# A change to a kernel

A Trainium2 kernel in Tile. Each change is traced through the code before it is run; then its result is given, and at the end why.

## The inputs

From the reference program:

~~~python
D_MODEL = 1024
BATCH = 1
SEQ = 256
DEPTH = 1
CHUNK = 64
HEAD_DIM = 64
FOX_HEADS = 8
HGRN_HEADS = 8
FOX_WIDTH = FOX_HEADS * HEAD_DIM
HGRN_WIDTH = HGRN_HEADS * HEAD_DIM
N_BRANCHES = 2
Q_BLOCK = 128
N_EXPERTS = 16
N_GROUPS = 4
EXPERTS_PER_GROUP = N_EXPERTS // N_GROUPS
TOP_K = 2
D_EXPERT = D_MODEL
MOE_BLOCK = 512
LN_EPS = 1e-5
RMS_EPS = 1e-6
MASK_VALUE = -1e30
ALPHA = (2 * DEPTH) ** 0.25
BETA = (8 * DEPTH) ** -0.25
IN_SIZES = (FOX_WIDTH, FOX_WIDTH, FOX_WIDTH, FOX_HEADS, HGRN_WIDTH, HGRN_WIDTH, HGRN_WIDTH, HGRN_WIDTH, N_BRANCHES * D_MODEL)
N_IN = sum(IN_SIZES)
VALUE_SLOTS = (2, 6)
FOX_F_SLOT = 3
kernel_name = 'hybrid_fox_hgrn2_grouped_moe_deepnorm'
_drawn_inputs = setup_inputs
def setup_inputs(seed: int = 0) -> dict:
    key = jax.random.key(seed)
    ks = jax.random.split(key, 24)
    nrm = jax.random.normal
    f32 = jnp.float32
    col_scale = jnp.concatenate([jnp.full((s,), BETA if i in VALUE_SLOTS else 1.0, f32) for i, s in enumerate(IN_SIZES)])
    fox_f_off = sum(IN_SIZES[:FOX_F_SLOT])
    b_in = 0.02 * nrm(ks[4], (DEPTH, N_IN), f32)
    b_in = b_in.at[:, fox_f_off:fox_f_off + FOX_HEADS].add(jnp.linspace(1.0, 4.0, FOX_HEADS))
    return {
        'x': nrm(ks[0], (BATCH, SEQ, D_MODEL), f32),
        'ln_in_g': 1.0 + 0.02 * nrm(ks[1], (D_MODEL,), f32),
        'ln_in_b': 0.02 * nrm(ks[2], (D_MODEL,), f32),
        'w_in': nrm(ks[3], (DEPTH, D_MODEL, N_IN), f32) * D_MODEL ** -0.5 * col_scale,
        'b_in': b_in,
        'w_fox_branch': nrm(ks[5], (DEPTH, FOX_WIDTH, D_MODEL), f32) * FOX_WIDTH ** -0.5 * BETA,
        'hgrn_lb_logits': 0.1 * nrm(ks[6], (DEPTH, HGRN_WIDTH), f32),
        'hgrn_norm_g': 1.0 + 0.02 * nrm(ks[7], (DEPTH, HGRN_WIDTH), f32),
        'w_hgrn_branch': nrm(ks[8], (DEPTH, HGRN_WIDTH, D_MODEL), f32) * HGRN_WIDTH ** -0.5 * BETA,
        'w_mix_out': nrm(ks[9], (DEPTH, D_MODEL, D_MODEL), f32) * D_MODEL ** -0.5 * BETA,
        'b_mix_out': 0.02 * nrm(ks[10], (DEPTH, D_MODEL), f32),
        'ln1_g': 1.0 + 0.02 * nrm(ks[11], (DEPTH, D_MODEL), f32),
        'ln1_b': 0.02 * nrm(ks[12], (DEPTH, D_MODEL), f32),
        'router_w': nrm(ks[13], (D_MODEL, N_EXPERTS), f32) * D_MODEL ** -0.5,
        'router_b': 0.01 * nrm(ks[14], (N_EXPERTS,), f32),
        'expert_w1': nrm(ks[15], (DEPTH, N_EXPERTS, D_MODEL, D_EXPERT), f32) * D_MODEL ** -0.5,
        'expert_w3': nrm(ks[16], (DEPTH, N_EXPERTS, D_MODEL, D_EXPERT), f32) * D_MODEL ** -0.5 * BETA,
        'expert_w2': nrm(ks[17], (DEPTH, N_EXPERTS, D_EXPERT, D_MODEL), f32) * D_EXPERT ** -0.5 * BETA,
        'ln2_g': 1.0 + 0.02 * nrm(ks[18], (DEPTH, D_MODEL), f32),
        'ln2_b': 0.02 * nrm(ks[19], (DEPTH, D_MODEL), f32),
    }
def setup_inputs(seed=0):
    import zlib
    import numpy as np
    out = dict(_drawn_inputs(seed))
    spreads = {}
    factors = {'hgrn_norm_g': 22.971,
     'ln2_g': 24.3,
     'ln2_b': 23.848,
     'b_mix_out': 2.724,
     'router_b': 2.692}
    for name, (base, spread) in spreads.items():
        noise = np.random.default_rng([zlib.crc32(name.encode()), seed]).standard_normal(out[name].shape)
        drawn = base * np.exp(spread * noise) if base else spread * noise
        out[name] = __import__('jax').numpy.asarray(drawn.astype(out[name].dtype))
    for name, factor in factors.items():
        out[name] = (out[name] * factor).astype(out[name].dtype)
    return out
~~~

## The kernel

This version passes the check below. Parts that the changes do not touch are left out, as marked.

~~~python
from contextlib import ExitStack
import numpy as np
import concourse.bass as bass
import concourse.tile as tile
from concourse import mybir
from concourse._compat import with_exitstack
F32 = mybir.dt.float32
F32R = mybir.dt.float32r
I32 = mybir.dt.int32
AF = mybir.ActivationFunctionType
OP = mybir.AluOpType
AX = mybir.AxisListType.X
ET = mybir.EngineType
PSUM = bass.MemoryType.PSUM
T, D, NE, S = 256, 1024, 16, 64
# ... lines 16 to 22 left out
for _name, _w in (("ing", 8), ("inb", 8), ("id", 128), ("bhf", 4), ("bhq", 4), ("bq", 4), ("bk", 4), ("bg", 16),
                  ("lb", 4), ("g1", 8), ("b1", 8), ("wff", 64), ("wr", 128), ("u", 256),
# ... lines 25 to 36 left out
def trunk(ctx: ExitStack, tc: tile.TileContext, x, cst_d, rows_d, wf, we, lvl_d, out):
    nc = tc.nc
    V, A, G, PE = nc.vector, nc.scalar, nc.gpsimd, nc.tensor
    def pool(name, bufs=1, **kw):
# ... lines 41 to 45 left out
    const = ctx.enter_context(tc.tile_pool(name="const", bufs=1))
    X = ctx.enter_context(tc.tile_pool(name="x", bufs=1))
    HI = ctx.enter_context(tc.tile_pool(name="hi", bufs=4))
    ring = ctx.enter_context(tc.tile_pool(name="ring", bufs=5))
    GP = tc.alloc_tile_pool(name="gp", bufs=1)
    P2 = tc.alloc_tile_pool(name="p2", bufs=1)
    P1 = tc.alloc_tile_pool(name="p1", bufs=4, side="right")
    PB = tc.alloc_tile_pool(name="pb", bufs=1, side="right")
    ps = ctx.enter_context(tc.tile_pool(name="ps", bufs=1, space=PSUM))
    ctx.enter_context(tc.manual_schedule(engines={ET.PE, ET.Activation, ET.DVE, ET.Pool}))
    def bank(tag, shape, name=None):
        return ps.tile(shape, F32, name=name or tag, tag=tag, bufs={"g": 4, "s": 2, "o": 2}[tag])
    xraw = X.tile([128, 2, D], F32, name="raw")
# ... lines 59 to 81 left out
    def C(name):
        a, b = _C[name]
        return cst[:, a:b]
# ... lines 85 to 87 left out
    ident, U, iota = C("id"), C("u"), C("io")
    tri = U[:, 0:128]
    ones_c = U[:, 128:256]
    eps_in = const.tile([128, 2], F32, name="eps")
    sm = const.tile([128, 96], F32, name="sm")
    hst = [P2.tile([128, 384], F32, name=f"hst{i}") for i in range(2)]
    V.memset(hst[0], 0.0)
    V.memset(eps_in[:, 0:1], LN_EPS)
    V.memset(eps_in[:, 1:2], RMS_EPS)
    G.memset(hst[1], 0.0)
    A.activation(sm[:, 90:91], eps_in[:, 0:1], AF.Exp)
    wp = bank("s", [128, 384])
    def warm(n, w):
        for _ in range(n):
            PE.matmul(wp[:, 0:w], hst[0][:, 0:128], hst[0][:, 0:w], start=True, stop=True)
    warm(11, 128)
    def mvs(tt):
        return sm[:, 48 + 2 * tt:50 + 2 * tt]
    def stats(tt, c, src, n=256):
        V.bn_stats(sm[:, 24 * tt + 6 * c:24 * tt + 6 * c + 6], src)
    def ln_scale(tt, n):
        mv = mvs(tt)
        V.bn_aggr(mv, sm[:, 24 * tt:24 * tt + 6 * n])
        A.activation(mv[:, 1:2], mv[:, 1:2], AF.Sqrt, bias=eps_in[:, 0:1])
        V.reciprocal(mv[:, 1:2], mv[:, 1:2])
        return mv
# ... lines 114 to 118 left out
    def prep(u):
# ... lines 120 to 122 left out
        hi = HI.tile([128, 512], F32R, name="hi", tag="hi")
        lo = HI.tile([128, 512], F32R, name="lo", tag="lo")
        if u in (28, 30):
            V.tensor_copy(hi, src)
        else:
            A.copy(hi, src)
        (G if on_pool(u) else V).tensor_sub(lo, src, hi.bitcast(F32))
        split[u] = hi, lo
# ... lines 131 to 133 left out
    def mm(u, tts=(0, 1)):
        i, c = u // 8, u % 8
        hi, lo = split[u]
        rh, rl = operands[i]()
        if KIND[i] == "tm":
            for tt in tts:
                if c == 0:
                    tmp[tt] = ([(bank("g", [128, 256]), 0), (bank("o", [128, 256]), 256)] if i == 14 and tt == 1
                               else [(bank("g", [128, 512]), 0)])
                t = slice(tt * 128, (tt + 1) * 128)
                for p, a in tmp[tt]:
                    b = a + 512 // len(tmp[tt])
                    PE.matmul(p, rh[:, c, t], hi[:, a:b], start=c == 0, stop=False, skip_group_check=True)
                    PE.matmul(p, rh[:, c, t], lo[:, a:b], start=False, stop=False, skip_group_check=True)
                    PE.matmul(p, rl[:, c, t], hi[:, a:b], start=False, stop=c == 7, skip_group_check=True)
                if c == 7:
                    done.append((i, tt, [p for p, _ in tmp[tt]]))
# ... lines 151 to 153 left out
        if k0 == 0:
            tmp["p"] = bank("g", [128, T])
        p = tmp["p"]
        for kk in range(4):
            k, w = k0 + kk, slice(kk * 128, (kk + 1) * 128)
            PE.matmul(p, hi[:, w], rh[:, k, :], start=k == 0, stop=False)
            PE.matmul(p, hi[:, w], rl[:, k, :], start=False, stop=False)
            PE.matmul(p, lo[:, w], rh[:, k, :], start=False, stop=k == nk - 1)
        if k0 + 4 == nk:
            done.append((i, c // 2 if nk == 8 else c, p))
# ... lines 164 to 168 left out
    def x_norm(tt, h):
        mv = mvs(tt)
        c = slice(h * 512, (h + 1) * 512)
        V.tensor_scalar(xraw[:, tt, c], xraw[:, tt, c], mv[:, 0:1], mv[:, 1:2], op0=OP.subtract, op1=OP.mult)
    xq = {}
    def x_turn(tt, j):
        p = bank("gggo"[j] if tt == 0 else "gsog"[j], [128, 2, 128])
        for i in range(2):
            k = 2 * j + i
            PE.transpose(p[:, i, :], xraw[:, tt, k * 128:(k + 1) * 128], ident)
        xq[tt, j] = p
    def x_affine(tt, j):
# ... lines 181 to 184 left out
        for i in range(2):
            k = slice(2 * j + i, 2 * j + i + 1)
            if j % 2 == 0:
                V.tensor_scalar(xt[:, i, :], p[:, i, :], C("ing")[:, k], C("inb")[:, k], op0=OP.mult, op1=OP.add)
            else:
                A.activation(xt[:, i, :], p[:, i, :], AF.Identity, bias=C("inb")[:, k], scale=C("ing")[:, k])
# ... lines 191 to 193 left out
    def x_lo(tt, j):
        at = slice(2 * j, 2 * j + 2), slice(tt * 128, (tt + 1) * 128)
        (G if j == 3 or (tt, j) == (1, 1) else V).tensor_sub(xl[:, at[0], at[1]], xq[tt, j], xh[:, at[0], at[1]].bitcast(F32))
# ... lines 197 to 202 left out
    ln_scale(0, 2)
# ... lines 204 to 220 left out
    V.bn_aggr(mvs(1), sm[:, 24:36])
# ... lines 222 to 224 left out
    A.activation(mvs(1)[:, 1:2], mvs(1)[:, 1:2], AF.Sqrt, bias=eps_in[:, 0:1])
    V.reciprocal(mvs(1)[:, 1:2], mvs(1)[:, 1:2])
# ... lines 227 to 258 left out
    resid = [lambda: (G.tensor_scalar(bA, bA, ALPHA, 0.0, op0=OP.mult, op1=OP.add),
                      G.tensor_scalar(gA, gA, ALPHA, 0.0, op0=OP.mult, op1=OP.add)),
             lambda: G.tensor_add(bA, bA, bM)]
    for tt in range(2):
        resid.append(lambda tt=tt: G.tensor_mul(xraw[:, tt, :], xraw[:, tt, :], gA))
        resid.append(lambda tt=tt: G.tensor_add(xraw[:, tt, :], xraw[:, tt, :], bA))
# ... lines 265 to 267 left out
    e0, e1 = lbt[:, 12:16], lbt[:, 16:20]
# ... lines 269 to 271 left out
    def small():
        V.tensor_tensor(e0, C("lb"), C("lb"), op=OP.subtract)
        A.activation(e0, e0, AF.Exp)
        V.reciprocal(e1, e0)
        V.tensor_mul(e0, e0, e1)
        V.tensor_tensor(lb, e0, e0, op=OP.subtract)
        V.tensor_scalar(omlb, lb, -1.0, 1.0, op0=OP.mult, op1=OP.add)
        V.tensor_scalar(nbhf, C("bhf"), -1.0, None, op0=OP.mult)
    def small2():
        wff3 = C("wff").rearrange("p (k c) -> p k c", c=8)
# ... lines 282 to 288 left out
    def p4(dt=F32, shape=(128, 4, T)):
        return P1.tile(list(shape), dt, name="p4", tag="p4")
# ... lines 291 to 297 left out
    late = {}
# ... lines 299 to 302 left out
    def ev_hf(b, p):
        A.activation(lf[:, b, :], p, AF.Sigmoid, bias=C("bhf")[:, b:b + 1])
        A.activation(hk[:, b, :], p, AF.Sigmoid, bias=nbhf[:, b:b + 1], scale=-1.0)
        V.tensor_scalar(lf[:, b, :], lf[:, b, :], omlb[:, b:b + 1], lb[:, b:b + 1], op0=OP.mult, op1=OP.add)
        V.tensor_scalar(hk[:, b, :], hk[:, b, :], omlb[:, b:b + 1], None, op0=OP.mult)
    def ev_hq(b, p):
        A.activation(hqt[:, b, :], p, AF.Sigmoid, bias=C("bhq")[:, b:b + 1])
        V.scalar_tensor_tensor(hqt[:, b, :], p, C("bhq")[:, b:b + 1], hqt[:, b, :], op0=OP.add, op1=OP.mult)
    def ev_hg(tt, p):
        if tt == 0:
            late["hgs"] = GP.tile([128, 2, 512], F32, name="hgs", tag="a")
        V.tensor_add(late["hgs"][:, tt, :], p[0], RB("bhg"))
    def hg_gate(tt):
        h = late["hgs"]
        s = P2.tile([128, 512], F32, name="sg", tag="st", bufs=4)
        A.activation(s, h[:, tt, :], AF.Sigmoid)
        G.tensor_mul(h[:, tt, :], h[:, tt, :], RB("ng"))
        G.tensor_mul(h[:, tt, :], h[:, tt, :], s)
    def ev_q(b, p):
        V.tensor_scalar(qT[:, b, :], p, C("bq")[:, b:b + 1], -0.125, op0=OP.add, op1=OP.mult)
    def ev_k(b, p):
        A.activation(kT[:, b, :], p, AF.Identity, bias=C("bk")[:, b:b + 1])
# ... lines 325 to 331 left out
    def hgrn_general(oh):
        lv = [P2.tile([128, 3, 128], F32, name="lv", tag="st", bufs=4) for _ in range(2)]
        for i in range(2):
            G.dma_start(lv[i], lvl_d[:, 3 * i:3 * i + 3, :])
        for j in range(4):
            B = P2.tile([128, T], F32, name="B", tag="b", bufs=2)
            V.tensor_tensor_scan(B, rst, lf[:, j, :], 0.0, OP.mult, OP.add)
# ... lines 339 to 341 left out
            def scores(q, k, put):
                for hh in range(2):
                    r = slice(64 * hh, 64 * hh + 64)
                    p = bank("s", [128, 256])
# ... lines 346 to 355 left out
            scores(hqt[:, j, :], hk[:, j, :], masked(ident))
            for i in range(6):
# ... lines 358 to 367 left out
                A.activation(k, k, AF.Exp, scale=-1.0)
# ... lines 369 to 385 left out
            V.tensor_scalar(q[:, 192:256], B[:, 192:256], Bc[:, 2, 63:64], None, op0=OP.add)
            V.tensor_copy(q[:, 128:192], B[:, 128:192])
            V.tensor_scalar(k[:, 0:64], dd[:, 0:64], Bc[:, 1, 63:64], None, op0=OP.add)
# ... lines 389 to 393 left out
            for hh in range(2):
                r = slice(64 * hh, 64 * hh + 64)
                st = sts[hh]
                p = bank("s", [128, 128])
# ... lines 398 to 409 left out
    def h_exps(j):
# ... lines 411 to 415 left out
        V.tensor_tensor_scan(B, rst, lf[:, j, :], 0.0, OP.mult, OP.add)
# ... lines 417 to 422 left out
        A.activation(kp, Dd, AF.Exp, scale=-1.0)
        V.tensor_add(ex[:, 0:2], r[:, 0:3:2], r[:, 1:4:2])
        V.scalar_tensor_tensor(ex[:, 2:6:3], r[:, 1:3], 2.0, r[:, 0:4:3], op0=OP.mult, op1=OP.add)
# ... lines 426 to 439 left out
    def h_scores(h):
# ... lines 441 to 443 left out
        p = bank("s", [128, 384])
# ... lines 445 to 455 left out
    def h_out(h):
        if h == 0:
            H["o"] = [bank("o", [128, 512]) for _ in range(2)]
# ... lines 459 to 465 left out
    def h_range2():
        H["pr"] = bank("g", [1, 128])
        PE.transpose(H["pr"], hrg[:, 32:33], ident)
# ... lines 469 to 475 left out
    def h_square(tt):
        H["q", tt] = sq = P2.tile([128, 512], F32, name="sq", tag="st", bufs=4)
        A.copy(sq, H["o"][tt])
        G.tensor_mul(sq, sq, sq)
    def h_sum(tt):
        V.tensor_reduce(rms[:, 8 * tt:8 * tt + 8], H["q", tt].rearrange("p (h d) -> p h d", d=64), AX, OP.add)
    def h_rms():
        A.activation(rms, rms, AF.Sqrt, bias=eps_in[:, 1:2], scale=1.0 / 64)
        V.reciprocal(rms, rms)
    def h_norm(tt):
# ... lines 486 to 488 left out
        G.tensor_mul(ot, ot, late["hgs"][:, tt, :])
    def feat_pe(ot):
        p = bank("g", [128, 4, 128])
        for j in range(4):
            PE.transpose(p[:, j, :], ot[:, j * 128:(j + 1) * 128], ident)
# ... lines 494 to 503 left out
    def f_proj():
        pf = bank("g", [16, T])
# ... lines 506 to 512 left out
    def f_turn():
        F["p"] = bank("g", [128, 2, 16])
        for tt in range(2):
            PE.transpose(F["p"][:, tt, :], F["ffs"][:, tt * 128:(tt + 1) * 128], ident[0:16, 0:16])
    def f_log():
        p = F["p"]
        f0 = f[:, 0, :].rearrange("p (a b) -> p a b", b=8)
        V.tensor_tensor(f0, p[:, :, 0:8], RB("bff")[:, None, :].to_broadcast([128, 2, 8]), op=OP.add)
        V.tensor_tensor(f0, f0, p[:, :, 8:16], op=OP.add)
# ... lines 522 to 530 left out
    def f_sum(j):
        pF = bank("g", [128, 2, 2, 128])
# ... lines 533 to 541 left out
    def f_mask(j):
        pF = F.pop(("F", j))
        nf = late["P3"].tile([128, 2, 3, 128], F32, name="nf", bufs=2)
        mk = C("mk")[:, None, :].to_broadcast([128, 2, 128])
        V.tensor_tensor(nf[:, :, 0, :], pF[:, :, 0, :], mk, op=OP.add)
        V.tensor_tensor(nf[:, :, 2, :], pF[:, :, 1, :], mk, op=OP.add)
        A.copy(nf[:, :, 1, :], pF[:, :, 0, :])
        F["n", j] = nf
    def f_scores(h):
        j, hh = h // 2, h % 2
        r = slice(64 * hh, 64 * hh + 64)
        p = bank("s", [128, 384])
# ... lines 554 to 556 left out
    def f_soft(h):
        p = F.pop(("s", h))
        nfh = F["n", h // 2][:, h % 2].rearrange("p b s -> p (b s)")
        L = late["P3"].tile([128, 384], F32, name="L", bufs=3)
        for tt, c in ((0, slice(0, 128)), (1, slice(128, 384))):
            i = slice(8 * tt + h, 8 * tt + h + 1)
            V.tensor_tensor_reduce(L[:, c], p[:, c], nfh[:, c], 1.0, 3e38, OP.add, OP.min, mn[:, i])
            A.activation(L[:, c], L[:, c], AF.Exp, bias=mn[:, i], scale=-1.0, accum_out=sums[:, i])
        F["L", h] = L
    def f_flip(h):
        L = F.pop(("L", h))
        pt = bank("s", [128, 384])
        for i in range(3):
            PE.transpose(pt[:, i * 128:(i + 1) * 128], L[:, i * 128:(i + 1) * 128], ident)
        F["t", h] = pt
    def f_probs(h):
        pts = late["P3"].tile([128, 384], F32, name="pts", bufs=2)
        A.copy(pts, F.pop(("t", h)))
        F["P", h] = pts
    def f_out(h):
        if h == 0:
            F["o"] = [bank("o", [128, 512]) for _ in range(2)]
        of, pts = F["o"], F.pop(("P", h))
# ... lines 580 to 583 left out
    def f_norm():
        V.reciprocal(rs, sums)
        for tt in range(2):
            ot = late["P3"].tile([128, 512], F32, name="ot", bufs=2)
# ... lines 588 to 591 left out
    def ev_gate(n):
        def ev(b, p):
            i = 4 * n + b
            A.activation(late["gates"][:, i, :], p, AF.Sigmoid if i >= NID else AF.Identity, bias=C("bg")[:, i:i + 1])
        return ev
    NID = 10
    def gate_bulk(a, b):
        g = late["gates"][:, a:b, :]
        A.activation(g, g, AF.Sigmoid)
    def ev_fox(b, p):
        V.tensor_mul(late["gates"][:, b, :], p, late["gates"][:, b, :])
    def ev_hgrn(b, p):
        g = late["gates"]
        V.tensor_mul(g[:, 8 + b, :], p, g[:, 8 + b, :])
        G.tensor_add(g[:, b, :], g[:, b, :], g[:, 8 + b, :])
    def mix_split(b):
        g, mh, ml = late["gates"][:, b:b + 2, :], late["mh"][:, b:b + 2, :], late["ml"][:, b:b + 2, :]
        A.copy(mh, g)
        V.tensor_sub(ml, g, mh.bitcast(F32))
    rT = {}
    def mix_add(half, tt, ps):
        for i, p in enumerate(ps):
            w = 512 // len(ps)
            c = slice(half * 512 + i * w, half * 512 + (i + 1) * w)
            V.tensor_add(xraw[:, tt, c], xraw[:, tt, c], p)
        for i in range(2):
# ... lines 618 to 624 stand in the diff
                PE.transpose(q[:, i, :], xraw[:, tt, k * 128:(k + 1) * 128], ident)
        return q
    def mix_copy(tt, q, n=1):
        for a in range(n):
            c = slice(4 // n * a, 4 // n * (a + 1))
            A.copy(rT[tt][:, c, :], q[:, c, :])
    wg = const.tile([128, 8, 16], F32, name="wg")
    cb = const.tile([128, 16], F32, name="cb")
    cm = const.tile([128, 16], F32, name="cm")
    W = {}
    def w_scale():
        wr3 = C("wr").rearrange("p (k e) -> p k e", e=16)
        W["t"] = t = late["P3"].tile([128, 8, 16], F32, name="wt")
        W["s"] = s = late["P3"].tile([128, 2, 16], F32, name="ws")
        V.tensor_tensor(wg, wr3, C("g1")[:, :, None].to_broadcast([128, 8, 16]), op=OP.mult)
        V.tensor_tensor(t, wr3, C("b1")[:, :, None].to_broadcast([128, 8, 16]), op=OP.mult)
        for i, v in enumerate((wg, t)):
            V.tensor_reduce(s[:, i, :], v.rearrange("p k e -> p e k"), AX, OP.add)
    def w_sums():
        W["p"] = bank("g", [128, 32])
        PE.matmul(W["p"], ones_c, W["s"].rearrange("p i e -> p (i e)"), start=True, stop=True)
    def w_centre():
        p = W["p"].rearrange("p (i e) -> p i e", e=16)
        V.tensor_add(cb, p[:, 1, :], C("br"))
        V.tensor_scalar(cm, p[:, 0, :], 1.0 / D, None, op0=OP.mult)
        V.tensor_tensor(wg, wg, cm[:, None, :].to_broadcast([128, 8, 16]), op=OP.subtract)
    evac.update({0: ev_hv, 1: ev_hf, 2: ev_hq, 3: ev_hg, 4: ev_q, 5: ev_k, 6: ev_v, 11: ev_fox, 12: ev_hgrn,
                 13: lambda tt, p: mix_add(0, tt, p)})
    for n in range(4):
        evac[7 + n] = ev_gate(n)
    operands[11] = lambda: (oF["h"], oF["l"])
    operands[12] = lambda: (oH["h"], oH["l"])
    operands[13] = operands[14] = lambda: (late["mh"], late["ml"])
    exl = {}
    order = []
    for e in range(0, NE, 2):
        order += [(e, m) for m in range(4)] + [(e + 1, m) for m in range(4)]
        order += [(e, 4), (e + 1, 4), (e, 5), (e + 1, 5)] if e < LAST else [(e, 4), (e, 5), (e + 1, 4), (e + 1, 5)]
    nxt = [0]
    home = {}
    free = []
    def load_exp(pl, n=1):
        for _ in range(n):
            if nxt[0] >= len(order):
                free.append(pl)
# ... lines 670 to 687 stand in the diff
    at(post, 4, small2)
    at(post, 9, small3)
    at(post, 3, small)
    at(pe, 6, f_proj)
    at(post, 6, f_copy)
    at(pe, 7, f_turn)
    at(post, 8, f_log)
    for n, r in enumerate(resid):
        at(post, 4 + n, r)
    at(post, 12, h_ln, (0, 1, 2, 3))
    at(post, 12, f_log2)
    for h in range(8):
        at(pe, 17 + h, h_out, h)
        at(pe, max(16, 15 + h), h_scores, h)
        at(post, max(16, 15 + h), h_mask, h)
    for j in range(4):
        at(post, 13 + 2 * j, h_exps, j)
        at(post, 14 + 2 * j, h_mul, j)
    at(post, 20, h_range1)
    at(pe, 21, h_range2)
    at(post, 21, h_range3)
    at(post, 20, hg_gate, 0)
    at(post, 21, hg_gate, 1)
    at(post, 24, h_check)
    at(post, 24, h_square, 0)
    at(post, 25, h_square, 1)
    at(post, 25, h_sum, 0)
    at(post, 26, h_sum, 1)
    at(post, 26, h_rms)
    at(post, 27, h_norm, 0)
    at(post, 27, h_norm, 1)
    def h_feat_pe(tt):
        if tt == 0:
            oH["h"], oH["l"] = p4(F32R), p4(F32R)
        H["f", tt] = feat_pe(H["ot", tt])
    def h_feat(tt):
        feat_split(H["f", tt], oH, tt)
    for tt in range(2):
        at(pe if tt else mid, 28 + tt, h_feat_pe, tt)
        at(post, 29, h_feat, tt)
    def phase3():
        P2.release()
        GP.release()
        late["GA"] = ctx.enter_context(tc.tile_pool(name="ga", bufs=1))
# ... lines 732 to 738 stand in the diff
        at(post, 29 + 2 * j, f_mask, j)
    for h in range(8):
        at(pe, 32 + h, f_out, h)
    for h in range(8):
        at(pe, 31 + h, f_flip, h)
        at(post, 31 + h, f_probs, h)
    for h in range(8):
        at(pe, 30 + h, f_scores, h)
        at(post, 30 + h, f_soft, h)
    at(post, 39, f_norm)
    at(post, 39, gate_bulk, 0, 5)
    at(post, 40, gate_bulk, 5, NID)
    def o_feat_pe(tt):
        F["q", tt] = feat_pe(F["ot", tt])
    def o_feat(tt):
        feat_split(F["q", tt], oF, tt)
    for tt in range(2):
        at(pe, 40 + tt, o_feat_pe, tt)
        at(post, 40 + tt, o_feat, tt)
    def phase4():
        late["P3"].release()
        PB.release()
        late["E2"] = ctx.enter_context(tc.tile_pool(name="e2", bufs=2))
        load_exp(late["E2"], 2)
# ... lines 763 to 766 left out
    def mixed():
        mhl = X.tile([128, 2, 8, T], F32R, name="mhl", tag="w")
        late["mh"], late["ml"] = mhl[:, 0], mhl[:, 1]
# ... lines 770 to 772 left out
    def phase5():
        P1.release()
        late["RC"] = ctx.enter_context(tc.tile_pool(name="rc", bufs=1, side="right"))
        load_exp(late["RC"])
        load_exp(late["GA"])
    at(post, 53, phase5)
    at(post, 53, lambda: A.activation(sm[:, 90:91], eps_in[:, 0:1], AF.Sqrt))
# ... lines 780 to 782 left out
    def copy0(tt):
        mix_copy(tt, W["q"][tt])
    for tt in range(2):
        at(pe, 57, turn0, tt)
        at(post, 57, copy0, tt)
    def logits(half, tts=(0, 1)):
        for tt in tts:
            if half == 0:
                W["l", tt] = bank("g", [128, 16])
            for i in range(4):
                k = 4 * half + i
                PE.matmul(W["l", tt], rT[tt][:, i, :], wg[:, k, :], start=k == 0, stop=k == 7,
                          skip_group_check=True)
    at(mid, 58, logits, 0, (0,))
    at(pe, 59, logits, 0, (1,))
    for i in range(2, 60):
        for fn in pe.get(i, ()):
            fn()
        ready, done[:] = list(done), []
# ... lines 802 to 810 left out
        prep(2 * i + 4)
        for fn in mid.get(i, ()):
            fn()
        mm(2 * i + 1)
        if i % 4 == 3:
            if loaded[0] < 15:
                load_front(loaded[0])
                loaded[0] += 1
            else:
                load_exp(ring)
    raw = xraw
    pos = const.tile([128, 2, 16], F32, name="pos")
    gw = const.tile([128, 2, 16], F32, name="gw")
    sel = const.tile([128, 2, 16], F32, name="sel")
    lg = const.tile([128, 2, 16], F32, name="lg")
    t16 = const.tile([128, 5, 2, 16], F32, name="t16")
    t4 = const.tile([128, 2, 4], F32, name="t4")
    z = const.tile([128, 8, 2], F32, name="z")
    nmr = const.tile([128, 2], F32, name="nmr")
    cfl = const.tile([1, 1], I32, name="cfl")
    ga = const.tile([128, 16], F32, name="ga")
# ... lines 832 to 840 stand in the diff
        p = bank("g", [128, 128])
        for _ in range(n):
            PE.matmul(p, ident, ident, start=True, stop=True)
    mm(118, (0,))
# ... lines 845 to 873 stand in the diff
    GT = hiT[2][:, 256:512].rearrange("p (t s) -> p t s", t=2)
# ... lines 875 to 882 stand in the diff
        if half == 0:
            p = bank("g", [128, 4, 128])
            for i in range(4):
                k = 4 * nh + i
                PE.transpose(p[:, i, :], raw[:, tt, k * 128:(k + 1) * 128], ident)
            for i in range(4):
                k = 4 * nh + i
                A.activation(t[:, i, :], p[:, i, :], AF.Identity, bias=ga[:, 8 + k:9 + k], scale=ga[:, k:k + 1])
            return
        PE.matmul(acc[tt][nh], t[:, 0, :], zid, start=True, stop=False, skip_group_check=True)
        for i in range(1, 4):
            PE.matmul(acc[tt][nh][:, i * 128:(i + 1) * 128], t[:, i, :], ident, start=False, stop=False,
                      skip_group_check=True)
    d16 = C("desc")
    pm, w, s1, s2, n1 = [t16[:, i] for i in range(5)]
    def first(src, s, i):
        red(z[:, i], src)
        for tt in range(2):
            V.scalar_tensor_tensor(w[:, tt, :], src[:, tt, :], z[:, i, tt:tt + 1], d16, op0=OP.is_ge, op1=OP.mult)
        red(z[:, i + 1], w)
        if s is s1:
            V.tensor_tensor(n1, w, b2(z[:, i + 1], 16), op=OP.not_equal)
# ... lines 905 to 920 stand in the diff
    PE.matmul(pk[:, 1, :], tri, sel[:, 1, :], start=False, stop=True)
    V.tensor_tensor(pos, pk, sel, op=OP.mult)
    warm1(4)
    def gates():
        red(z[:, 0], lg)
        V.tensor_tensor(pm, lg, b2(z[:, 0], 16), op=OP.subtract)
        A.activation(pm, pm, AF.Exp)
        red(z[:, 1], pm, OP.add)
        V.reciprocal(z[:, 1], z[:, 1])
        V.tensor_tensor(pm, pm, b2(z[:, 1], 16), op=OP.mult)
        V.tensor_tensor(s1, s1, pm, op=OP.mult)
        V.tensor_tensor(s2, s2, pm, op=OP.mult)
        V.tensor_add(gw, s1, s2)
        red(z[:, 2], gw, OP.add)
        V.reciprocal(z[:, 2], z[:, 2])
        V.tensor_tensor(gw, gw, b2(z[:, 2], 16), op=OP.mult)
        pc = bank("g", [128, 16])
        PE.matmul(pc, ones_c, sel[:, 0, :], start=True, stop=False)
        PE.matmul(pc, ones_c, sel[:, 1, :], start=False, stop=True)
        V.tensor_reduce(sm[0:1, 60:61], pc[0:1, :], AX, OP.max)
        V.tensor_scalar(cfl, sm[0:1, 60:61], float(S), None, op0=OP.is_gt)
# ... lines 942 to 944 left out
    def gather(g):
        p = bank("g", [128, 4, 128])
        for i in range(4):
            k = 4 * g + i
            for tt in range(2):
                PE.matmul(p[:, i, :], raw[:, tt, k * 128:(k + 1) * 128], oneh2[:, tt, :], start=tt == 0, stop=tt == 1)
        return p
    def gather_put(g, p):
        t = xg[g]
        if g == 0:
            bc = lambda n: C(n)[:, 0:4, None].to_broadcast([128, 4, 128])
            V.tensor_tensor(t, p, bc("g1"), op=OP.mult)
            V.tensor_tensor(t, t, bc("b1"), op=OP.add)
        else:
            for i in range(4):
                A.activation(t[:, i, :], p[:, i, :], AF.Identity, bias=C("b1")[:, 4 + i:5 + i],
                             scale=C("g1")[:, 4 + i:5 + i])
    def gate_lists(e):
        V.tensor_tensor(oneh, oneh, gw[:, :, e:e + 2][:, :, :, None].to_broadcast([128, 2, 2, S]), op=OP.mult)
    def turn_lists():
        p = bank("g", [128, 2, 128])
        for tt in range(2):
            PE.transpose(p[:, tt, :], oneh2[:, tt, :], ident)
        A.copy(GT, p)
    def up(e, m, halves=(0, 1), h=None):
        h = h or bank("g", [128, 512])
        for kh in halves:
# ... lines 972 to 978 stand in the diff
        p = bank("g", [128, 4, 128])
        for i in range(4):
            PE.transpose(p[:, i, :], sg[:, i * 128:(i + 1) * 128], ident)
        return p
    def down(e):
        py = [bank("g", [128, 512]) for _ in range(2)]
        for f in range(8):
            c0 = (f % 4) * 128 + (f // 4) * 64
            for nh in range(2):
                for a in range(2):
                    wt = exl[e + a, 4 + f // 4][f % 4]
                    PE.matmul(py[nh][64 * a:64 * a + 64, :], hT[a][:, c0:c0 + 64], wt[:, nh * 512:nh * 512 + 512],
                              start=f == 0, stop=f == 7)
            if f % 4 == 3:
                for a in range(2):
                    load_exp(home[e + a, 4 + f // 4])
        A.copy(y[0], py[0])
        V.tensor_copy(y[1], py[1])
    def combine():
        for tt in range(2):
            for nh in range(2):
                PE.matmul(acc[tt][nh], GT[:, tt, :], y[nh], start=False, stop=False, skip_group_check=True)
    def turn_lists2():
        p = [bank("g", [128, 2, 128]) for _ in range(2)]
        for a in range(2):
            for tt in range(2):
                for r in (slice(0, 64), slice(64, 128)):
                    PE.matmul(p[a][r, tt, :], oneh[:, tt, a, :], ident, start=True, stop=True)
        for a in range(2):
            A.copy(GT2[a], p[a])
    def down2(e, nh, parts):
        a = e % 2
        if parts[0] == 0:
            W["y"] = bank("g", [128, 512])
        py = W["y"]
        for f in range(2 * parts[0], 2 * parts[-1] + 2):
            c0 = (f % 4) * 128 + (f // 4) * 64
            r = slice(64 * (f % 2), 64 * (f % 2) + 64)
            PE.matmul(py[r, :], hT[a][:, c0:c0 + 64], exl[e, 4 + nh][f // 2][:, f % 2 * 512:f % 2 * 512 + 512],
                      start=f < 2, stop=f >= 6)
        if parts[-1] == 3:
            load_exp(home[e, 4 + nh])
            A.copy(y[nh], py)
    def combine2(e, nh, stop):
        for tt in range(2):
            PE.matmul(acc[tt][nh], GT2[e % 2][:, tt, :], y[nh], start=False, stop=stop, skip_group_check=True)
    par = {}
    def norm_params():
        pl = next(p for p in free if p is not late["E1"])
        a = pl.tile([128, 4096], F32, name="par", tag="w")
        homes = [ring] * 5 + [late["E2"]] * 2 + [late["GA"], late["RC"], X]
        for p in (pl, home[NE - 1, 4], home[NE - 1, 5]):
# ... lines 1031 to 1033 left out
        for i, n in enumerate(("g2", "b2")):
            for hf in range(2):
                p = bank("g", [128, 512])
                for k in range(4):
                    c = 4 * hf + k
                    PE.matmul(p[:, k * 128:(k + 1) * 128], C(n)[:, c:c + 1].to_broadcast([128, 128]), ident,
# ... lines 1040 to 1043 left out
    def more_slots():
# ... lines 1045 to 1047 left out
        sh = sm[:, 64:66]
        for e in range(NE):
            for m in range(6):
                G.dma_start(wt[m], we[e, m])
            for b in range(2):
                for tt in range(2):
                    V.tensor_scalar(sh[:, tt:tt + 1], pos[:, tt, e:e + 1], -float(S + 128 * b), None, op0=OP.add)
                    V.tensor_scalar(t2[:, tt, :], iota, sh[:, tt:tt + 1], None, op0=OP.is_equal)
                for kk in range(2):
                    p = bank("g", [128, 4, 128])
                    for i in range(4):
                        k = 4 * kk + i
                        for tt in range(2):
                            PE.matmul(p[:, i, :], raw[:, tt, k * 128:(k + 1) * 128], t2[:, tt, :],
                                      start=tt == 0, stop=tt == 1)
                    for i in range(4):
                        k = 4 * kk + i
                        V.tensor_scalar(t1[:, k, :], p[:, i, :], C("g1")[:, k:k + 1], C("b1")[:, k:k + 1],
                                        op0=OP.mult, op1=OP.add)
                pg = bank("g", [128, 2, 128])
                for tt in range(2):
                    V.tensor_scalar(t2[:, tt, :], t2[:, tt, :], gw[:, tt, e:e + 1], None, op0=OP.mult)
                    PE.transpose(pg[:, tt, :], t2[:, tt, :], ident)
                V.tensor_copy(t2[:, 2:4, :], pg)
                for fh in range(2):
                    h = {}
                    for m in (0, 2):
                        h[m] = bank("g", [128, 512])
                        for k in range(8):
                            c = (k % 4) * 1024 + fh * 512
                            PE.matmul(h[m], t1[:, k, :], wt[m + k // 4][:, c:c + 512], start=k == 0, stop=k == 7)
                    A.activation(sgm, h[0], AF.Sigmoid)
                    V.tensor_mul(hh, h[0], sgm)
                    V.tensor_mul(hh, hh, h[2])
                    pt = bank("g", [128, 4, 128])
                    for i in range(4):
                        PE.transpose(pt[:, i, :], hh[:, i * 128:(i + 1) * 128], ident)
                    V.tensor_copy(t3[:, 4 * fh:4 * fh + 4, :], pt)
                for nh in range(2):
                    py = bank("g", [128, 512])
                    for f in range(8):
                        i, c = (4 + f // 4, (f % 4) * 1024 + nh * 512) if e < LAST else (4 + nh, f * 512)
                        PE.matmul(py, t3[:, f, :], wt[i][:, c:c + 512], start=f == 0, stop=f == 7)
                    V.tensor_copy(yb, py)
# ... lines 1092 to 1120 stand in the diff
        if e == 0:
            residual(1, 0, 1)
            residual(1, 1, 0)
        up(e + 1, 0, (1,), h)
        A.activation(sg, h, AF.Sigmoid)
        V.tensor_mul(sg, sg, h)
        if e == 0:
            residual(1, 1, 1)
        h = up(e + 1, 2)
        V.tensor_mul(sg, sg, h)
        if e < LAST:
            find(e + 2)
            p = gather(0)
            gather_put(0, p)
        else:
            down2(e, 0, (0, 1, 2, 3))
        pt = turn_pe()
        A.copy(hT[1], pt.rearrange("p a b -> p (a b)"))
        if e < LAST:
            p = gather(1)
            gather_put(1, p)
# ... lines 1142 to 1150 left out
    A.activation(sm[:, 90:91], eps_in[:, 0:1], AF.Sqrt)
# ... lines 1152 to 1156 left out
    for tt in range(2):
# ... lines 1158 to 1160 left out
    for tt in range(2):
        mv = mvs(tt)
        stats(tt, 1, acc[tt][1])
        V.bn_aggr(mv, sm[:, 24 * tt:24 * tt + 12])
        A.activation(mv[:, 1:2], mv[:, 1:2], AF.Sqrt, bias=eps_in[:, 0:1])
    for tt in range(2):
        mv, o = mvs(tt), par["out"][:, tt, :]
        V.reciprocal(mv[:, 1:2], mv[:, 1:2])
        V.tensor_scalar(nmr[:, tt:tt + 1], mv[:, 0:1], mv[:, 1:2], -1.0, op0=OP.mult, op1=OP.mult)
        for nh in range(2):
            m = 1024 - (512, 192)[tt] if nh else 512
            if nh:
                c = slice(m, 1024)
                A.activation(o[:, c], acc[tt][1][:, m - 512:512], AF.Identity, bias=nmr[:, tt:tt + 1], scale=mv[:, 1:2])
                G.tensor_mul(o[:, c], o[:, c], par["g2"][:, c])
                G.tensor_add(o[:, c], o[:, c], par["b2"][:, c])
            c = slice(nh * 512, m)
            if m > nh * 512:
                V.scalar_tensor_tensor(o[:, c], acc[tt][nh][:, 0:m - nh * 512], mv[:, 0:1], par["g2"][:, c],
                                       op0=OP.subtract, op1=OP.mult)
                V.scalar_tensor_tensor(o[:, c], o[:, c], mv[:, 1:2], par["b2"][:, c], op0=OP.mult, op1=OP.add)
            c = slice(nh * 512, nh * 512 + 512)
# ... lines 1183 to 1190 left out
def layout(i):
# ... lines 1192 to 1194 left out
    fq, fk, fv, ff, hq, hf, hi, hg, gt = [slice(o[n], o[n + 1]) for n in range(9)]
    t = np.arange(128)
    tri = (t[:, None] <= t[None, :]).astype(np.float32)
    cst = {
        "ing": _cols(i["ln_in_g"]), "inb": _cols(i["ln_in_b"]), "bhf": _cols(b[hf]), "bhq": _cols(b[hq]),
        "bq": _cols(b[fq]), "bk": _cols(b[fk]), "bg": _cols(b[gt]), "lb": _cols(i["hgrn_lb_logits"][0]),
        "g1": _cols(i["ln1_g"][0]), "b1": _cols(i["ln1_b"][0]), "g2": _cols(i["ln2_g"][0]),
# ... lines 1202 to 1210 left out
    rows = {"bhi": b[hi], "bhg": b[hg], "ng": i["hgrn_norm_g"][0], "bv": b[fv], "bff": b[ff],
# ... lines 1212 to 1215 left out
    fr = [_tm(w[:, hi]), _fm(w[:, hf]), _fm(w[:, hq]), _tm(w[:, hg]), _fm(w[:, fq]), _fm(w[:, fk]), _tm(w[:, fv])]
# ... lines 1217 to 1219 left out
    we = np.stack([i["expert_w1"][0], i["expert_w3"][0], i["expert_w2"][0]], 1)
    w2 = we[LAST:, 2].reshape(NE - LAST, 8, 128, 2, 512).transpose(0, 3, 2, 1, 4).reshape(NE - LAST, 2, 128, 4096)
    we = we.reshape(NE, 3, 2, 4, 128, D).transpose(0, 1, 2, 4, 3, 5).reshape(NE, 6, 128, 4096)
    we = np.ascontiguousarray(we)
    we[LAST:, 4:6] = w2
    s, tt = t[:, None], t[None, :]
    lvl = np.stack([((s ^ tt) >= m) & ((s ^ tt) < 2 * m) & (s < tt) for m in (1, 2, 4, 8, 16, 32)], 1)
    return {
        "x": np.ascontiguousarray(i["x"][0]), "cst": np.ascontiguousarray(pack), "rows": rows,
        "wf": wf, "we": we, "lvl": lvl.astype(np.float32),
    }
def kernel(**inputs):
# ... lines 1232 to 1235 left out
    for name, a in layout(inputs).items():
        arrays[f"in_{name}_dram"] = a
        args.append(nc.dram_tensor(f"in_{name}_dram", a.shape, mybir.dt.from_np(a.dtype), kind="ExternalInput").ap())
    args.append(nc.dram_tensor("out_0_dram", (T, D), F32, kind="ExternalOutput").ap())
# ... lines 1240 to 1243 left out
~~~

## The check

Each version is built for the chip and then run in the instruction-level simulator with its race detector on. The run must end, and the outputs must be finite and agree with the reference within bounds. A version can fail by a data race, a semaphore race, a deadlock, NaN or inf, wrong values, a read of memory that it has not written, or a refusal by the build. The simulator fills memory that was never written with NaN and refuses most reads of bytes that still belong to an earlier tile. Tile gives a tile its slot at its first write; tiles of one tag take their slots in the order in which the code first writes them, while other ready work may be reordered; a deadlock over slots is found when the kernel is built.

## Change 1, to the kernel above

~~~diff
--- before.py
+++ after.py
@@ -618,7 +618,7 @@
             stats(tt, 2 * half + i, xraw[:, tt, half * 512 + i * 256:half * 512 + (i + 1) * 256])
     def mix_turn(half, tt, n=1):
         q = bank("s", [128, 4, 128])
-        rT[tt] = HI.tile([128, 4, 128], F32, name="rT", tag="lo" if tt else "hi")
+        rT[tt] = HI.tile([128, 4, 128], F32, name="rT", tag="lo" if tt > half else "hi")
         for a in range(n):
             for i in range(4 // n * a, 4 // n * (a + 1)):
                 k = 4 * half + i
@@ -670,18 +670,27 @@
                 return
             e, m = order[nxt[0]]
             home[e, m] = pl
-            parts = 4 if pl is late["E1"] or nxt[0] >= len(order) - 5 else 1
             if pl is late["E1"]:
-                exl[e, m] = [pl.tile([128, 1024], F32, name="w", tag="w") for _ in range(4)]
+                load_e1(e, m)
+                load_e1(e, m)
             else:
                 t = pl.tile([128, 4096], F32, name="w", tag="w")
                 exl[e, m] = [t[:, i * 1024:(i + 1) * 1024] for i in range(4)]
-            if parts == 4:
-                for i in range(4):
-                    nc.sync.dma_start(exl[e, m][i], we[e, m, :, i * 1024:(i + 1) * 1024])
-            else:
-                nc.sync.dma_start(t, we[e, m])
+                if nxt[0] >= len(order) - 5:
+                    for i in range(4):
+                        nc.sync.dma_start(exl[e, m][i], we[e, m, :, i * 1024:(i + 1) * 1024])
+                else:
+                    nc.sync.dma_start(t, we[e, m])
             nxt[0] += 1
+    def load_e1(e, m):
+        ts = exl.setdefault((e, m), [])
+        for _ in range(2):
+            t = late["E1"].tile([128, 1024], F32, name="w", tag="w")
+            nc.sync.dma_start(t, we[e, m, :, len(ts) * 1024:(len(ts) + 1) * 1024])
+            ts.append(t)
+    def wcol(e, m, k, nh):
+        t = exl[e, m][k]
+        return t[nh] if isinstance(t, list) else t[:, nh * 512:nh * 512 + 512]
     pe, mid, post = {}, {}, {}
     def at(d, i, fn, *a):
         d.setdefault(i, []).append(lambda: fn(*a))
@@ -732,7 +741,9 @@
         late["E1"] = ctx.enter_context(tc.tile_pool(name="e1", bufs=4))
         late["P3"] = tc.alloc_tile_pool(name="p3", bufs=1)
         late["gates"] = late["GA"].tile([128, 16, T], F32, name="gates", tag="w")
-        load_exp(late["E1"])
+        exl[0, 0] = [None, None]
+        load_e1(0, 0)
+        nxt[0] += 1
     at(pe, 29, phase3)
     for j in range(4):
         at(pe, 29 + 2 * j, f_sum, j)
@@ -832,9 +843,7 @@
     V.tensor_scalar(ga[:, 0:8], C("g1"), ALPHA, None, op0=OP.mult)
     V.tensor_scalar(ga[:, 8:16], C("b1"), ALPHA, None, op0=OP.mult)
     def norm1(tt):
-        mv = mvs(tt)
-        V.tensor_scalar(nmr[:, tt:tt + 1], mv[:, 0:1], mv[:, 1:2], -1.0, op0=OP.mult, op1=OP.mult)
-        A.activation(raw[:, tt, :], raw[:, tt, :], AF.Identity, bias=nmr[:, tt:tt + 1], scale=mv[:, 1:2])
+        A.activation(raw[:, tt, :], raw[:, tt, :], AF.Identity, bias=nmr[:, tt:tt + 1], scale=mvs(tt)[:, 1:2])
     def logit(tt):
         V.scalar_tensor_tensor(lg[:, tt, :], W["l", tt], mvs(tt)[:, 1:2], cb, op0=OP.mult, op1=OP.add)
     def warm1(n):
@@ -845,29 +854,42 @@
     mm(119, (0,))
     mm(118, (1,))
     mm(119, (1,))
+    loT = [HI.tile([128, 512], F32, name=f"f{i}", tag="lo") for i in range(4)]
     load_exp(ring)
     load_exp(X)
+    for i in range(2):
+        exl[0, 0][i] = loT[2 * i:2 * i + 2]
+        for nh in range(2):
+            nc.sync.dma_start(loT[2 * i + nh], we[0, 0, :, i * 1024 + nh * 512:i * 1024 + nh * 512 + 512])
+    SPLIT = nxt[0]
+    home[order[SPLIT]] = late["E1"]
+    load_e1(*order[SPLIT])
+    nxt[0] += 1
     p0, p1 = [p for _, _, p in done]
     mix_add(1, 0, p0)
+    mix_add(1, 1, p1)
+    for tt in range(2):
+        V.bn_aggr(mvs(tt), sm[:, 24 * tt:24 * tt + 24])
     q0 = mix_turn(1, 0)
     mix_copy(0, q0)
-    warm1(6)
-    ln_scale(0, 4)
-    mix_add(1, 1, p1)
+    warm1(4)
     q1 = mix_turn(1, 1)
-    mix_copy(1, q1, 2)
-    logits(1, (0,))
-    ln_scale(1, 4)
-    logits(1, (1,))
-    warm1(8)
-    logit(0)
-    logit(1)
+    for tt in range(2):
+        A.activation(mvs(tt)[:, 1:2], mvs(tt)[:, 1:2], AF.Sqrt, bias=eps_in[:, 0:1])
+        if tt == 0:
+            mix_copy(1, q1, 2)
+        logits(1, (tt,))
+        V.reciprocal(mvs(tt)[:, 1:2], mvs(tt)[:, 1:2])
+        V.tensor_scalar(nmr[:, tt:tt + 1], mvs(tt)[:, 0:1], mvs(tt)[:, 1:2], -1.0, op0=OP.mult, op1=OP.mult)
+    for tt in range(2):
+        logit(tt)
+        norm1(tt)
+    warm1(14)
     def b2(t, n):
         return t[:, :, None].to_broadcast([128, 2, n])
     def red(dst, src, op=OP.max):
         V.tensor_reduce(dst, src, AX, op)
     hiT = [HI.tile([128, 512], F32, name=f"e{i}", tag="hi") for i in range(4)]
-    loT = [HI.tile([128, 512], F32, name=f"f{i}", tag="lo") for i in range(4)]
     xg = [t.rearrange("p (k s) -> p k s", s=128) for t in hiT[0:2]]
     oneh = hiT[2][:, 0:256].rearrange("p (t a s) -> p t a s", t=2, a=2)
     oneh2 = hiT[2][:, 0:256].rearrange("p (t s) -> p t s", t=2)
@@ -875,8 +897,6 @@
     GT2 = oneh2, GT
     sg, hT, y = hiT[3], loT[0:2], loT[2:4]
     zid = hT[1]
-    G.memset(zid[:, 128:512], 0.0)
-    G.tensor_scalar(zid[:, 0:128], ident, 1.0, 0.0, op0=OP.mult, op1=OP.add)
     acc = [[bank("s" if tt else "o", [128, 512], f"acc{tt}{nh}") for nh in range(2)] for tt in range(2)]
     def residual(tt, nh, half):
         t = y[nh].rearrange("p (k s) -> p k s", s=128)
@@ -905,16 +925,12 @@
         V.tensor_tensor(s, w, b2(z[:, i + 1], 16), op=OP.is_equal)
     q4 = lambda t: t.rearrange("p a (g e) -> p (a g) e", e=4)
     first(lg, s1, 0)
-    norm1(0)
-    norm1(1)
     red(t4.rearrange("p a g -> p (a g)"), q4(n1), OP.min)
     V.scalar_tensor_tensor(q4(pm), t4.rearrange("p a g -> p (a g)")[:, :, None].to_broadcast([128, 8, 4]), -NEG,
                            q4(lg), op0=OP.mult, op1=OP.add)
     V.scalar_tensor_tensor(pm, s1, -2 * NEG, pm, op0=OP.mult, op1=OP.add)
     first(pm, s2, 2)
     V.tensor_add(sel, s1, s2)
-    residual(0, 0, 0)
-    warm1(3)
     pk = bank("g", [128, 2, 16])
     PE.matmul(pk[:, 0, :], tri, sel[:, 0, :], start=True, stop=True)
     PE.matmul(pk[:, 1, :], ones_c, sel[:, 0, :], start=True, stop=False)
@@ -972,7 +988,7 @@
             for k in range(4):
                 for nh in range(2):
                     PE.matmul(h[64 * nh:64 * nh + 64, :], xg[kh][:, k, 64 * (e % 2):64 * (e % 2) + 64],
-                              exl[e, m + kh][k][:, nh * 512:nh * 512 + 512], start=kh + k == 0, stop=kh == 1 and k == 3)
+                              wcol(e, m + kh, k, nh), start=kh + k == 0, stop=kh == 1 and k == 3)
             load_exp(home[e, m + kh])
         return h
     def turn_pe():
@@ -1092,29 +1108,57 @@
                     for tt in range(2):
                         PE.matmul(acc[tt][nh], t2[:, 2 + tt, :], yb, start=False, stop=True, skip_group_check=True)
     find(0)
-    gp = [gather(0)]
-    gather_put(0, gp[0])
-    gp.append(gather(1))
-    gather_put(1, gp[1])
+    def gather2(j):
+        p = bank("g", [128, 2, 128])
+        for i in range(2):
+            k = 2 * j + i
+            for tt in range(2):
+                PE.matmul(p[:, i, :], raw[:, tt, k * 128:(k + 1) * 128], oneh2[:, tt, :], start=tt == 0, stop=tt == 1)
+        for i in range(2):
+            k = 2 * j + i
+            t = xg[j // 2][:, k % 4, :]
+            if j % 2 == 0:
+                A.activation(t, p[:, i, :], AF.Identity, bias=C("b1")[:, k:k + 1], scale=C("g1")[:, k:k + 1])
+            else:
+                V.tensor_scalar(t, p[:, i, :], C("g1")[:, k:k + 1], C("b1")[:, k:k + 1], op0=OP.mult, op1=OP.add)
+    def up0(h, k):
+        for nh in range(2):
+            PE.matmul(h[64 * nh:64 * nh + 64, :], xg[k // 4][:, k % 4, 0:64], wcol(0, k // 4, k % 4, nh),
+                      start=k == 0, stop=False)
+        if k == 3:
+            load_e1(*order[SPLIT])
+    gather2(0)
+    gather2(1)
+    h0 = bank("g", [128, 512])
+    up0(h0, 0)
+    up0(h0, 1)
+    gather2(2)
+    gather2(3)
+    up0(h0, 2)
+    up0(h0, 3)
+    G.memset(zid[:, 128:512], 0.0)
+    G.tensor_scalar(zid[:, 0:128], ident, 1.0, 0.0, op0=OP.mult, op1=OP.add)
     gates()
     for e in range(0, NE, 2):
-        h = up(e, 0)
+        h = up(e, 0) if e else up(0, 0, (1,), h0)
         A.activation(sg, h, AF.Sigmoid)
         V.tensor_mul(sg, sg, h)
         if e:
             combine()
         gate_lists(e)
         if e == 0:
-            residual(0, 0, 1)
-            residual(0, 1, 0)
+            residual(0, 0, 0)
         h = up(e, 2)
         V.tensor_mul(sg, sg, h)
         if e == 0:
-            residual(0, 1, 1)
-            residual(1, 0, 0)
+            residual(0, 0, 1)
+            residual(0, 1, 0)
         if e == LAST:
             norm_params()
         (turn_lists if e < LAST else turn_lists2)()
+        if e == 0:
+            residual(0, 1, 1)
+            residual(1, 0, 0)
         h = up(e + 1, 0, (0,))
         p = turn_pe()
         A.copy(hT[0], p.rearrange("p a b -> p (a b)"))
~~~

### Trace

1. Hunks in order.
- `mix_turn`: the tag of `rT` becomes "lo" only for `tt > half`. Pool HI has 4 slots per tag.
- `load_exp`, `load_e1`, `wcol`: E1 (4 slots, tag "w") loads in pairs of [128,1024] tiles.
- `phase3`: `exl[0,0] = [None, None]`, loads quarters 2 and 3, `nxt` += 1, and `home[0,0]` is not set.
- `norm1`: the `nmr` write moves out.
- After `mm(119,(1,))`: `loT` is created earlier and DMA-filled with quarters 0 and 1 of `we[0,0]`. Half of `order[SPLIT]` loads, and the LN1 and logits code is reordered ("s", "g", "hi").
- The `zid` initialisation is removed here. `norm1`, `residual(0,0,0)` and `warm1(3)` are removed.
- `up` uses `wcol`.
- `gather2`, `up0` and `h0` ("g") are new, the `zid` initialisation comes later, and the `residual` calls shift.

2. Tags of `rT`. Half 0 gives tt0 "hi" and tt1 "lo", as before. Half 1 gives both "hi". The split tiles of units 116 to 119 use "hi", and their readers `mm(118)` and `mm(119)` precede `mix_copy` on PE without depending on it. `rT[0]` and `rT[1]` therefore get slots. `hiT[0..3]` are first written at `find(0)` or later, after `logits(1, ...)` has released both `rT`. "hi" closes no cycle.

3. "lo" slots. The four `loT` DMAs need all four slots, so they wait on the sync queue for `mm(119,(1,))` and `logits(0,(1,))`. Both are earlier in PE order. `load_exp(ring)` and `load_exp(X)` ahead of them wait only for front-weight and `mhl` readers, which are earlier too. No half-1 `rT` takes "lo" any more, which is what lets all four tiles stay live.

4. Contents of `exl[0,0]`. `setdefault` returns `[None, None]`, so `len(ts)` is 2 and then 3: columns 2048:3072 and 3072:4096, appended at indices 2 and 3. Indices 0 and 1 become lists, with `loT[2i+nh]` holding columns `i*1024+nh*512`. `wcol` returns `t[nh]` for these, the same data as the old slice. `more_slots` loads its own `wt`. The mapping is right.

5. Count of loads. `phase3` takes index 0, `phase4` takes 1 and 2, and `phase5` takes 3 and 4. The loop loads at `i % 4 == 3`, 15 times for i = 3..59. Fifteen weight groups and five ring slots suggest that five fronts load before the loop, leaving five expert loads, 5 to 9. The line that sets `loaded` is left out. Ring then takes 10 and X takes 11, so SPLIT = 12 = (2,0) on this count. The old code also called `load_exp(home[0,0])` = E1 as the first load inside `up`, which got the same index. The index-to-pool assignment is unchanged whatever SPLIT is.

6. E1 slots. Two slots hold quarters 2 and 3 of (0,0). The first `load_e1(*order[SPLIT])` fills the two free slots with quarters 0 and 1. The second, at `if k == 3`, waits for `up0(h0,2)` and `up0(h0,3)`, which are already issued. `exl[SPLIT]` then has four entries in order. Later E1 loads call `load_e1` twice on a fresh key, giving quarters 0 to 3.

7. Is `home[0,0]` read? For e = 0, `up(0, 0, (1,), h0)` reads only `home[0, 1]`, set by `load_exp(E2)`. `norm_params` indexes `home[NE-1, 4]` and `home[NE-1, 5]`. No printed line raises a missing key.

8. Accumulation in `h0`. `up0` at k = 0 sets `start` for partitions 0:64 and 64:128, which are different quadrants. k = 1..3 add, and `up` with kh = 1 has `kh + k == 0` false and stops at k = 3. This is the same eight terms as before. The `gather2(2)` and `gather2(3)` groups run in between in other tiles. The Trainium skill, PSUM — Partial Sum Buffer, says a `first_mm` clears bits only in its own bank, so `h0` keeps its bits.

9. "g" slots (4). The write order is `W["l",0]`, `W["l",1]`, p0 and p1 of group 14, then the `warm1(4)` tile. That tile needs a released slot: p0 is freed by `mix_add(1,0,p0)` on DVE, which depends only on `mm`. The `warm1(14)` tile and `pk` follow, and `logit` frees both `W["l"]` tiles. After that come gather2(0), gather2(1), `h0`, gather2(2), gather2(3), `pc`. Even under strict rotation `h0`'s slot is next wanted by the fourth tile after it. The third is `pc` and the fourth is `residual(0,0,0)`'s `p`, whose transposes come after `V.tensor_mul(sg, sg, h)`. Further on, `up(e,2)`'s `h` is consumed at once. The `h` of `up(e+1,0,(0,))` is followed by `turn_pe`'s tile and is finished before a fourth newer tile in the printed lines. No slot cycle appears.

10. LN1 statistics. Both `mix_add` calls write `stats` chunks 2 and 3 before `bn_aggr` over 24 columns. Sqrt, reciprocal and `nmr` follow per tt, before `logit` and `norm1`. `mix_turn(1, tt)` transposes raw `xraw` after `mix_add` and before `norm1` overwrites it in place, and Tile orders that write-after-read. `q0` and `q1` take the two "s" slots, whose half-0 tiles `copy0` freed. ACT order is copy q0, sqrt0, copy q1, sqrt1, norm1. PE order is q0, warm, q1, logits. Each wait points backwards.

11. `gather2`. `xg[j//2][:, k%4, :]` gives k = 0,1 and 2,3 in `xg[0]` and k = 4..7 in `xg[1]`, each scaled by `g1[k]` and shifted by `b1[k]`. One engine reads each bank, with one PSUM input. `up0(h0,0)` and `up0(h0,1)` read slices written by gather2(0), and k = 2,3 those of gather2(1). `raw` is normalised by then.

12. Does reuse of `loT` destroy weights? `zid = hT[1] = loT[1]` holds quarter 0, nh = 1, read by `up0(h0,0)`. The memset and identity write come after `up0(h0,3)` in program order and together cover columns 0:512. `y = loT[2:4]` holds quarter 1, read in `up0(h0,1)` and first rewritten in `residual(0,0,0)`. `hT[0]` is rewritten after `turn_pe`. All are same-tile dependencies that Tile tracks.

13. `residual` order. (0,0,0) precedes (0,0,1). (0,1,0) writes `y[1]` and (0,1,1) reads it. (1,0,0) writes `y[0]` after (0,0,1) has read it. The unchanged (1,0,1), (1,1,0) and (1,1,1) follow, all before `A.copy(hT[1], ...)` replaces `zid`. The first `zid` read comes after its initialisation. `acc` banks in "o" and "s" are free once p1 and `q1` are evacuated. `gates()` still precedes `gate_lists(0)`.

14. Space and legality. No pool grows. The new DMAs are fp32 to fp32 on the sync queue, and the GpSimd writes touch only SBUF.

15. Weighing. No certain fault was found. The riskiest new access is the use of `loT` as weight storage followed by the `zid` and `y` overwrites. It is closed by `G.memset(zid[:, 128:512], 0.0)` standing after `up0(h0, 3)`, and by the tag change freeing "lo". A slot deadlock through left-out lines remains possible. The version is expected to pass.

Verdict before the run: it passes the check (chance of passing: 80 in 100).

### Result

The version passed the check.

## Why change 1 passed

A near version deadlocked:

~~~text
DeadlockException: Deadlock detected!
Tile w_3544 (needed by I-3545, InstDMACopy from kernel.py::689) is waiting for a slot of tag 'w' (without tag= or offset=, a tile's tag is its name) of pool 'e1' (bufs=4); all of that tag's slots are held by w_2096, w_2098, w_3411, w_3413.
Tile rT_3437 (needed by I-3443, InstTensorCopy from kernel.py::630) is waiting for a slot of tag 'lo' of pool 'hi' (bufs=4); all of that tag's slots are held by f0_3399, f1_3400, f2_3401, f3_3402.
Tile w_3575 (needed by I-3576, InstDMACopy from kernel.py::683) is waiting for a slot of tag 'w' (without tag= or offset=, a tile's tag is its name) of pool 'e2' (bufs=2); all of that tag's slots are held by w_2796, w_2798.
[cut]
~~~

From that version to this one:

~~~diff
--- before.py
+++ after.py
@@ -619,5 +619,5 @@
     def mix_turn(half, tt, n=1):
         q = bank("s", [128, 4, 128])
-        rT[tt] = HI.tile([128, 4, 128], F32, name="rT", tag="lo" if tt else "hi")
+        rT[tt] = HI.tile([128, 4, 128], F32, name="rT", tag="lo" if tt > half else "hi")
         for a in range(n):
             for i in range(4 // n * a, 4 // n * (a + 1)):
@@ -855,5 +855,4 @@
     mm(118, (1,))
     mm(119, (1,))
-    hiT = [HI.tile([128, 512], F32, name=f"e{i}", tag="hi") for i in range(4)]
     loT = [HI.tile([128, 512], F32, name=f"f{i}", tag="lo") for i in range(4)]
     load_exp(ring)
@@ -891,4 +890,5 @@
     def red(dst, src, op=OP.max):
         V.tensor_reduce(dst, src, AX, op)
+    hiT = [HI.tile([128, 512], F32, name=f"e{i}", tag="hi") for i in range(4)]
     xg = [t.rearrange("p (k s) -> p k s", s=128) for t in hiT[0:2]]
     oneh = hiT[2][:, 0:256].rearrange("p (t a s) -> p t a s", t=2, a=2)
~~~

The weak point is the "lo" tag of pool `hi` (`bufs=4`). The change creates `loT` right after `mm(119, (1,))` and writes all four tiles at once by DMA with quarters 0 and 1 of `we[0, 0]`. They then stay live as `hT`, `zid` and `y` through the expert loop, so no later tile can get a "lo" slot.

The line that keeps this right is `tag="lo" if tt > half else "hi"`. With `half` = 1 the test is false for both `tt` values, so both `rT` tiles take "hi". The earlier holders of those slots are all released once `mm(118)` and `mm(119)` have run.

The near version kept `tag="lo" if tt else "hi"`. Its other difference, the earlier `tile()` calls for `hiT`, takes no slot, since a tile gets its slot at its first write. The message shows `rT_3437` waiting for a "lo" slot held by `f0_3399` to `f3_3402`. `logits(1, (1,))` reads that tile, and routing and the `up0` readers of `loT` stand behind it, so the cycle closes. The waits of `w_3544` and `w_3575` likely follow from it, since their slots are freed by `up0` and `up`.

The rule comes from the check's statement and the message: tiles of one tag get slots in write order, and a full tag blocks. In the original kernel the old tag was safe because `loT` was first written only after `mix_copy(1, q1, 2)`. The build found the deadlock, so no program resulted.

The trace in hindsight. Step 3 decided it: it saw that the four `loT` tiles fill "lo" and that no half-1 `rT` asks for that tag any more. Step 2 closed the matching risk on "hi". Steps 2, 5 and 9 are false in details that do not change the verdict. Step 2 names `mm(118)` and `mm(119)` as the readers of units 116 to 119, but `mm(u)` reads only `split[u]`, so units 116 and 117 are read by `mm(116)` and `mm(117)`. Step 5 counts 15 loads in the loop, but `mm(119, ...)` is issued after the loop and `done` then holds two entries, so the pass i = 59 cannot reach `mm(2 * i + 1)` or the load behind it: the count is 14, which gives SPLIT = 11 on the same guess. On that guess `phase5`, at step 53 of the loop, also comes after the ring loads at i = 43, 47 and 51 and does not take indices 3 and 4. Step 9 puts `W["l",0]` and `W["l",1]` before p0 and p1, but the banks of group 14 are first written at `c == 0`, unit 112 (i = 56), before `logits` at 58 and 59; it also omits the `warm1(4)` tile after `pk`. Step 5 rested on a guess about `loaded`, whose line is left out; the value SPLIT = 12 is not printed, but steps 6 and 7 do not need it. Steps 2 and 9 rested partly on left-out lines (`find`, parts of the unit loop and the expert loop). The result settles the doubt left in step 15: the build found no slot deadlock through the left-out lines. Behaviour on a chip: not run.

To carry over. When a change moves the first write of long-lived tiles earlier so that they fill every slot of a tag, list each tile with that tag whose first write comes later and check that none is needed before the holders are released.
